# A change to a kernel

A Trainium2 kernel in Tile. Each change is traced through the code before it is run; then its result is given, and at the end why.

## The inputs

From the reference program:

~~~python
D_MODEL = 1024
BATCH = 1
SEQ = 256
DEPTH = 2
DEC_BATCH = 8
DEC_SEQ = 8
PAST_LEN = 1024
PAGE_SIZE = 128
MIX_W = D_MODEL
SSD_W = MIX_W // 2
SSD_HD = 64
SSD_H = SSD_W // SSD_HD
SSD_N = 128
SSD_G = 2
SSD_CONV = 4
SSD_CHUNK = 128
SSD_CONV_DIM = SSD_W + 2 * SSD_G * SSD_N
POOL_W = MIX_W // 4
POOL_WINDOWS = (2, 4, 8, 16)
POOL_GC = POOL_W // len(POOL_WINDOWS)
POOL_KEEP = max(POOL_WINDOWS) - 1
NSA_W = MIX_W // 4
NSA_HD = 64
NSA_H = NSA_W // NSA_HD
CMP_STRIDE = 16
CMP_LEN = 2 * CMP_STRIDE
CMP_HID = 2 * NSA_HD
SLC_BLOCK = 64
N_SELECT = 16
WINDOW = 512
Q_BLOCK = 128
ROPE_DIM = NSA_HD // 4
ROPE_THETA = 500000.0
D_FF = 4 * D_MODEL
FFN_CONV = 3
RMS_EPS = 1e-6
OFF_Z = SSD_W
OFF_XBC = OFF_Z + SSD_CONV_DIM
OFF_DT = OFF_XBC + SSD_H
OFF_POOL = OFF_DT + POOL_W
OFF_Q = OFF_POOL + NSA_W
OFF_KV = OFF_Q + 6 * NSA_HD
IN_W = OFF_KV + 3 * NSA_H
IN_SPLITS = (OFF_Z, OFF_XBC, OFF_DT, OFF_POOL, OFF_Q, OFF_KV)
kernel_name = 'hymba_ssd_pool_nsa_decode_step'
~~~

The reference program's inputs, by name, type and shape:

~~~text
x_prompt: float32 [1, 256, 1024]
x_sample: float32 [8, 8, 1024]
cache_nsa_kv: float32 [2, 80, 128, 4, 64]
page_table: int32 [8, 8]
state_nsa_win: float32 [2, 8, 512, 2, 64]
state_ssd_conv: float32 [2, 8, 3, 1024]
state_ssm: float32 [2, 8, 8, 64, 128]
state_pool: float32 [2, 8, 15, 256]
state_ffn_conv: float32 [2, 8, 2, 4096]
norm_mix_pre: float32 [2, 1024]
w_in: float32 [2, 1024, 2452]
ssd_conv_w: float32 [2, 4, 1024]
ssd_conv_b: float32 [2, 1024]
ssd_dt_bias: float32 [2, 8]
ssd_a_log: float32 [2, 8]
ssd_d: float32 [2, 8]
ssd_norm: float32 [2, 512]
pool_w: float32 [2, 4, 64, 64]
pool_scale: float32 [2, 256]
nsa_pe_k: float32 [2, 32, 64]
nsa_pe_v: float32 [2, 32, 64]
nsa_w1_k: float32 [2, 32, 64, 128]
nsa_w1_v: float32 [2, 32, 64, 128]
nsa_w2_k: float32 [2, 128, 64]
nsa_w2_v: float32 [2, 128, 64]
w_out: float32 [2, 1024, 1024]
norm_mix_post: float32 [2, 1024]
norm_ffn_pre: float32 [2, 1024]
ffn_w_gate: float32 [2, 1024, 4096]
ffn_w_val: float32 [2, 1024, 4096]
ffn_conv_w: float32 [2, 3, 4096]
ffn_conv_b: float32 [2, 4096]
ffn_w_down: float32 [2, 4096, 1024]
norm_ffn_post: float32 [2, 1024]
~~~

## The kernel

This version passes the check below. Parts that the changes do not touch are left out, as marked.

~~~python
import numpy as np
D, T, L = 1024, 320, 2
TOK = [(0, 128), (128, 128), (256, 64)]
NEG = -1.0e30
EPS = 1e-6
_o = 0
for _n, _w in (("ID", 128), ("ONE", 128), ("TRI", 128), ("TRIU", 128), ("TRIS", 64), ("TRIUS", 64), ("GM", 128), ("SEL", 256), ("REP", 192),
               ("CAU", 128), ("CMP", 32), ("HS", 12), ("NEW", 8), ("WOLD", 8), ("COS", 24), ("SIN", 24), ("RW", 2),
               ("IC", 32), ("J1", 14), ("BM", 4)):
    globals()["C_" + _n] = _o
    _o += _w
NCST = _o
V_MPRE, V_MPOST, V_FPRE, V_FPOST, V_CW, V_CB, V_SN, V_PS, V_FW, V_FB, V_D, V_DTB, V_AL = (
    0, 8, 16, 24, 32, 64, 72, 76, 78, 174, 206, 210, 218)
NV = 226
OUTS = {
    "o_y": (128, 8, 320), "o_rows": (2, 128, 3, 384), "o_winold": (2, 8, 504, 128),
    "o_conv": (2, 128, 8, 27), "o_ssp": (2, 128, 512), "o_sss": (2, 128, 8, 512),
    "o_pool": (2, 128, 2, 135), "o_ffn": (2, 128, 32, 18),
}
def constants():
    f = np.float32
# ... lines 23 to 61 left out
def prep(a):
    cc = np.ascontiguousarray
    A = {}
# ... lines 65 to 67 left out
    vec, wg, wd, wna, wnb, w1, w2, pw = [], [], [], [], [], [], [], []
# ... lines 69 to 79 left out
        def group(w):
            g.append(w.reshape(8, 128, 2, 128).transpose(2, 1, 0, 3).reshape(2, 128, 1024))
# ... lines 82 to 132 left out
    rs = rows[:, :64, 2].reshape(L, 8, 8, 6, 64)
# ... lines 134 to 143 left out
def build(ctx, tc, nc, A):
# ... lines 145 to 148 left out
    AF, OP = mybir.ActivationFunctionType, mybir.AluOpType
    X, XY = mybir.AxisListType.X, mybir.AxisListType.XY
    PE, DVE, ACT, POOL, SP = nc.tensor, nc.vector, nc.scalar, nc.gpsimd, nc.sync
    def pool(n, b, **k):
        return ctx.enter_context(tc.tile_pool(name=n, bufs=b, **k))
    one = pool("one", 1)
    raw_p = pool("raw", 3)
    wh_p = pool("wh", 3)
    wl_p = pool("wl", 2)
    xn_p = pool("xn", 1)
    w8_p = pool("w8", 6)
# ... lines 160 to 167 left out
    s2 = pool("s2", 2)
# ... lines 169 to 173 left out
    def n2(shape, name):
        return n2_p.tile(shape, F32, name=name, tag="n2")
    def d2(name):
        return d2_p.tile([128, 512], F32, name=name, tag="d2")
    def tmp(name):
        return tmp_p.tile([128, 455], F32, name=name, tag="tmp")
    def pairs(name, n=2):
        ts = [A_p.tile([128, 2, T], F32, name=name, tag="A") for _ in range(n)]
        return ts, [ts[i // 2][:, i % 2] for i in range(2 * n)]
    def n1(name):
        return n1_p.tile([128, 128], F32, name=name, tag="n1")
    def d1(name, dt=F32):
        return d1_p.tile([128, 256], dt, name=name, tag="d1")
    def io(name, n):
        return io_p.tile([128, 270], F32, name=name, tag="io")[:, :n]
    def nst(name):
        return ns.tile([128, 512], F32, name=name, tag="ns")
    def sdt(name):
        return sd.tile([128, 512], F32, name=name, tag="sd")
    xd = dram.tile([128, 8, T], F32, name="xd")
    def load_x(src):
        ts, x = pairs("x", 4)
        for i in range(4):
            SP.dma_start(ts[i], src[:, 2 * i:2 * i + 2])
        return x
    x = load_x(A["xT"])
    cst = one.tile([128, NCST], F32, name="cst")
    pt = one.tile([1, 64], I32, name="pt")
    ident = cst[:, C_ID:C_ID + 128]
    ones = cst[:, C_ONE:C_ONE + 128]
    def mm(out, l, r, start=True, stop=True):
        return PE.matmul(out, l, r, start=start, stop=stop, skip_group_check=True)
    def transpose(out, in_):
        k = in_.shape[0]
        return PE.transpose(out, in_, ident[:k, :k])
    def tt(eng, out, a, b, op):
        return eng.tensor_tensor(out, a, b, op)
    def samp(ap, w, o, n):
        return ap.rearrange("p (b w) -> p b w", w=w)[:, :, o:o + n]
    def b8(ap):
        return ap.rearrange("p (b q) -> p b q", q=8)
    def hp(a):
        return a.rearrange("p (h d) -> p h d", h=8)
    def rms(S, width):
        ps = sdt("ss")
        for j, (t0, n) in enumerate(TOK):
            mm(ps[:n, j:j + 1], S[:, t0:t0 + n], ones[:, 0:1])
        v = s2.tile([128, 3], F32, name="ms", tag="ms")
        POOL.memset(v, 1.0)
        DVE.tensor_scalar(v[:, 0:2], ps[:, 0:2], 1.0 / width, EPS, op0=OP.mult, op1=OP.add)
        DVE.tensor_scalar(v[:64, 2:3], ps[:64, 2:3], 1.0 / width, EPS, op0=OP.mult, op1=OP.add)
        y = s2.tile([128, 3], F32, name="rs", tag="rs")
        t = s2.tile([128, 3], F32, name="rt", tag="rt")
        DVE.tensor_scalar(y.bitcast(I32), v.bitcast(I32), -0.5, 1597463007.0, op0=OP.mult, op1=OP.add)
        for _ in range(3):
            tt(DVE, t, y, y, OP.mult)
            DVE.scalar_tensor_tensor(t, t, -0.5, v, op0=OP.mult, op1=OP.mult)
            DVE.scalar_tensor_tensor(y, t, 1.5, y, op0=OP.add, op1=OP.mult)
        pb = sdt("rb")
        for j, (t0, n) in enumerate(TOK):
            dg = tmp("dg")[:, :128]
            DVE.tensor_scalar(dg[:n, :n], ident[:n, :n], y[:n, j:j + 1], None, op0=OP.mult)
            mm(pb[:, t0:t0 + n], ones[:n, :], dg[:n, :n])
        rb = s2.tile([128, T], F32, name="rb", tag="rb")
        ACT.activation(rb, pb[:, :T], AF.Copy)
        return y, rb
    def split_into(h, lo, src):
        ACT.activation(h, src, AF.Copy)
        tt(DVE, lo, src, h.bitcast(F32), OP.subtract)
    def wsplit(src, width=1024):
        w = raw_p.tile([128, 1024], F32, name="raw", tag="raw")
        SP.dma_start(w[:, :width], src)
        h = wh_p.tile([128, 1024], F32R, name="wh", tag="wh")
        lo = wl_p.tile([128, 1024], F32R, name="wl", tag="wl")
        split_into(h[:, :width], lo[:, :width], w[:, :width])
        return h, lo
    def mtile(hl, xh, xl, step=128, off=0, slot=0):
        ps = (big, sd, ns)[slot].tile([128, 512], F32, name="mt", tag=("big", "sd", "ns")[slot])
        h, lo = hl
        n = len(xh)
        for k in range(n):
            s = slice(step * k + off, step * k + off + 128)
            mm(ps[:, :T], h[:, s], xh[k], start=k == 0, stop=False)
            mm(ps[:, :T], h[:, s], xl[k], start=False, stop=False)
            mm(ps[:, :T], lo[:, s], xh[k], start=False, stop=k == n - 1)
        return ps
    def sq_acc(S, src, first, eng):
        if first:
            ACT.activation(S, src, AF.Square)
        else:
            q = tmp("sq")[:, :T]
            ACT.activation(q, src, AF.Square)
            tt(eng, S, S, q, OP.add)
    def prenorm(x, wcol, vec, upd):
        xh = xn_p.tile([128, 8, T], F32R, name="xh", tag="xh")
        xl = xn_p.tile([128, 8, T], F32R, name="xl", tag="xl")
        S = s2.tile([128, T], F32, name="S", tag="S")
        for k in range(8):
            if upd is not None:
                upd(x, k)
            w = vec[:, wcol + k:wcol + k + 1]
            ACT.activation(xh[:, k], x[k], AF.Identity, scale=w)
            DVE.scalar_tensor_tensor(xl[:, k], x[k], w, xh[:, k].bitcast(F32), op0=OP.mult, op1=OP.subtract)
            sq_acc(S, x[k], k == 0, POOL if k % 2 else DVE)
        return [xh[:, k] for k in range(8)], [xl[:, k] for k in range(8)], S
    def updater(mixo, w, rb):
        def f(x, k):
            t = tmp("xt")[:, :T]
            DVE.scalar_tensor_tensor(t, mixo[k], w(k), rb, op0=OP.mult, op1=OP.mult)
            tt(POOL if k % 2 else DVE, x[k], x[k], t, OP.add)
        return f
    def gather(l, src, g):
        t = w8_p.tile([128, 16, 128], F32, name="cache", tag="w8")
        with tc.manual_schedule(engines={SP.engine}):
            for i in range(16):
                r = SP.value_load(pt[0:1, 16 * g + i:16 * g + i + 1], min_val=0, max_val=79)
                SP.dma_start(t[:, i], A[src][l, bass.ds(r, 1)].rearrange("o p c -> (o p) c"))
        return t
    def params(l):
        c = SimpleNamespace(l=l)
        c.vec = s2.tile([128, NV], F32, name="vec", tag="vec")
        SP.dma_start(c.vec, A["vec"][l])
        c.V = lambda i: c.vec[:, i:i + 1]
        return c
    def natural(c):
        l = c.l
        c.q2 = [A_p.tile([128, j, 256], F32, name="qn", tag="A") for j in (2, 1)]
        c.qn = [c.q2[0][:, 0], c.q2[0][:, 1], c.q2[1][:, 0]]
        c.gd = s1.tile([128, 3, 20], F32, name="gd", tag="gd")
        c.kvn = s1.tile([128, 3, 384], F32, name="kvn", tag="kvn")
        for t_ in (c.qn[2], c.gd[:, 2], c.kvn[:, 2]):
            POOL.memset(t_[64:128], 0.0)
        rn8 = s1.tile([128, 3], F32, name="rn8", tag="rn8")
        DVE.tensor_scalar(rn8, c.rn, 0.125, None, op0=OP.mult)
        for src, width in (("wna", 276), ("wnb", 384)):
            pss = [nst("nat") for _ in TOK]
            for k in range(8):
                if k % 2 == 0:
                    hh, ll = wsplit(A[src][l][:, k:k + 2].rearrange("p k c -> p (k c)"), 2 * width)
                s = slice((k % 2) * width, (k % 2) * width + width)
                for (t0, n), ps in zip(TOK, pss):
                    mm(ps[:n, :width], c.xh[k][:, t0:t0 + n], hh[:, s], start=k == 0, stop=False)
                    mm(ps[:n, :width], c.xl[k][:, t0:t0 + n], hh[:, s], start=False, stop=False)
                    mm(ps[:n, :width], c.xh[k][:, t0:t0 + n], ll[:, s], start=False, stop=k == 7)
            for j, ((t0, n), ps) in enumerate(zip(TOK, pss)):
                if src == "wna":
                    ACT.activation(c.qn[j][:n], ps[:n, :256], AF.Copy, scale=rn8[:n, j:j + 1])
                    DVE.tensor_scalar(c.gd[:n, j], ps[:n, 256:276], c.rn[:n, j:j + 1], None, op0=OP.mult)
                else:
                    ACT.activation(c.kvn[:n, j], ps[:n, :384], AF.Copy, scale=c.rn[:n, j:j + 1])
    def rope(t, j0, nj, heads, stride):
        co = cst[:, C_COS + 8 * j0:C_COS + 8 * (j0 + nj)].rearrange("p (j d) -> p j d", j=nj)
        si = cst[:, C_SIN + 8 * j0:C_SIN + 8 * (j0 + nj)].rearrange("p (j d) -> p j d", j=nj)
        v = t.rearrange("p j (h s) -> p j h s", s=stride)
# ... lines 328 to 337 left out
    def gates_dt(c):
        c.gt = gt = s1.tile([128, 3, 12], F32, name="gt", tag="gt")
        ACT.activation(gt, c.gd[:, :, 0:12], AF.Exp, scale=-1.0)
        DVE.tensor_scalar(gt, gt, 1.0, None, op0=OP.add)
        DVE.reciprocal(gt, gt)
        sh = [128, 3, 8]
        xd, e_, dn, s_, q_, dt, an = [s1.tile(sh, F32, name=n, tag=n) for n in ("xd", "e_", "dn", "s_", "q_", "dt", "an")]
# ... lines 345 to 348 left out
        DVE.tensor_scalar(dn, e_, 2.0, None, op0=OP.add)
# ... lines 350 to 355 left out
        DVE.scalar_tensor_tensor(dn, dn, 1.0, s_, op0=OP.add, op1=OP.mult)
        DVE.tensor_scalar(xd, xd, 0.0, None, op0=OP.max)
        DVE.scalar_tensor_tensor(dt, dn, 2.0, xd, op0=OP.mult, op1=OP.add)
        ea = s1.tile([128, 8], F32, name="ea", tag="ea")
        ACT.activation(ea, c.vec[:, V_AL:V_AL + 8], AF.Exp)
        DVE.scalar_tensor_tensor(an, dt, -1.0, ea[:, None, :].to_broadcast(sh), op0=OP.mult, op1=OP.mult)
        c.dt, c.an = dt, an
    def xbc(c):
        l, V = c.l, c.V
        _, c.xsT = pairs("xsT")
        _, c.BC = pairs("BC")
        scv = io("scv", 192).rearrange("p (m b k) -> p m b k", m=8, b=8)
        SP.dma_start(scv, A["s_conv"][l])
        ocv = io("ocv", 216).rearrange("p (m k) -> p m k", m=8)
        for m in range(8):
            ps = mtile(wsplit(A["wg"][l, m // 2, m % 2]), c.xh, c.xl)
            ext = tmp("ext")
            es = ext[:, 259:347]
            POOL.memset(ext[:, 0:3], 0.0)
            POOL.tensor_copy(samp(es, 11, 0, 3), scv[:, m])
            tt(DVE, ext[:, 3:259], ps[:, 0:256], c.rb[:, 0:256], OP.mult)
            tt(DVE, samp(es, 11, 3, 8), b8(ps[:, 256:T]), b8(c.rb[:, 256:T]), OP.mult)
            POOL.tensor_copy(ocv[:, m, 0:3], ext[:, 256:259])
            POOL.tensor_copy(ocv[:, m, 3:27].rearrange("p (b k) -> p b k", k=3), samp(es, 11, 8, 3))
            cv = tmp("cv")
            DVE.tensor_scalar(cv[:, 0:344], ext[:, 0:344], V(V_CW + 4 * m), None, op0=OP.mult)
            for k in range(1, 4):
                DVE.scalar_tensor_tensor(cv[:, 0:344], ext[:, k:k + 344], V(V_CW + 4 * m + k), cv[:, 0:344],
                                         op0=OP.mult, op1=OP.add)
            dst = c.xsT[m] if m < 4 else c.BC[m - 4]
            ACT.activation(dst[:, 0:256], cv[:, 0:256], AF.Silu, bias=V(V_CB + m))
            ACT.activation(b8(dst[:, 256:T]), samp(cv[:, 259:347], 11, 0, 8), AF.Silu, bias=V(V_CB + m))
        SP.dma_start(A["o_conv"][l], ocv)
    def zgate(c):
        _, c.sz = pairs("sz")
        for m in range(4):
            ps = mtile(wsplit(A["wg"][c.l, 4 + m // 2, m % 2]), c.xh, c.xl)
            tt(DVE, c.sz[m], ps[:, :T], c.rb, OP.mult)
            ACT.activation(c.sz[m], c.sz[m], AF.Silu)
    def pooling(c):
        l = c.l
        spl = io("spl", 240).rearrange("p (m b k) -> p m b k", m=2, b=8)
        SP.dma_start(spl, A["s_pool"][l])
        opl = io("opl", 270).rearrange("p (m k) -> p m k", m=2)
        ic = cst[:, C_IC:C_IC + 32].rearrange("p (m t) -> p m t", m=2)
        lo_, hi_ = slice(0, 64), slice(64, 128)
        c.pld = []
        for m in range(2):
            ps = mtile(wsplit(A["wg"][l, 6, m]), c.xh, c.xl)
            pex, ua, ub, pld = tmp("pex"), tmp("ua"), tmp("ub"), tmp("pld")
            es = pex[:, 271:455]
            POOL.memset(pex[:, 0:15], 0.0)
            POOL.tensor_copy(samp(es, 23, 0, 15), spl[:, m])
            tt(DVE, pex[:, 15:271], ps[:, 0:256], c.rb[:, 0:256], OP.mult)
            tt(DVE, samp(es, 23, 15, 8), b8(ps[:, 256:T]), b8(c.rb[:, 256:T]), OP.mult)
            POOL.tensor_copy(opl[:, m, 0:15], pex[:, 256:271])
            POOL.tensor_copy(opl[:, m, 15:135].rearrange("p (b k) -> p b k", k=15), samp(es, 23, 8, 15))
            tt(POOL, ua[:, 1:455], pex[:, 1:455], pex[:, 0:454], OP.add)
            if m == 0:
                tt(POOL, ub[hi_, 3:455], ua[hi_, 3:455], ua[hi_, 1:453], OP.add)
            else:
                tt(POOL, ub[:, 3:455], ua[:, 3:455], ua[:, 1:453], OP.add)
                tt(POOL, ua[:, 7:455], ub[:, 7:455], ub[:, 3:451], OP.add)
                tt(POOL, ub[hi_, 15:455], ua[hi_, 15:455], ua[hi_, 7:447], OP.add)
            tt(POOL, ua[lo_, 15:31], ua[lo_, 15:31], ic[lo_, m], OP.mult)
            tt(POOL, ub[hi_, 15:31], ub[hi_, 15:31], ic[hi_, m], OP.mult)
            for r, s in ((lo_, ua), (hi_, ub)):
                rw = cst[r, C_RW + m:C_RW + m + 1]
                DVE.scalar_tensor_tensor(pld[r, 0:256], s[r, 15:271], rw, pex[r, 15:271], op0=OP.mult, op1=OP.subtract)
                DVE.scalar_tensor_tensor(b8(pld[r, 256:T]), samp(s[r, 271:455], 23, 15, 8), rw,
                                         samp(pex[r, 271:455], 23, 15, 8), op0=OP.mult, op1=OP.subtract)
            c.pld.append(pld)
        SP.dma_start(A["o_pool"][l], opl)
    def pool_out(c):
        for m in range(2):
            ps = sdt("pl")
            mm(ps[:, :T], c.w2[:, 160 + 128 * m:288 + 128 * m], c.pld[m][:, :T])
            s = c.V(V_PS + m)
            ACT.activation(c.mh[:, 4 + m], ps[:, :T], AF.Copy, scale=s)
            DVE.scalar_tensor_tensor(c.ml[:, 4 + m], ps[:, :T], s, c.mh[:, 4 + m].bitcast(F32),
                                     op0=OP.mult, op1=OP.subtract)
    CH = [(0, 128, C_TRI, C_TRIU), (128, 128, C_TRI, C_TRIU), (256, 64, C_TRIS, C_TRIUS)]
    def ssd(c):
        l, V, an, dt, xsT, BC = c.l, c.V, c.an, c.dt, c.xsT, c.BC
        ps = sdt("ac")
        acn = s1.tile([128, 3, 16], F32, name="acn", tag="acn")
        POOL.memset(acn[64:128, 2], 0.0)
        for i, (t0, n, tri, triu) in enumerate(CH):
            mm(ps[:n, 16 * i:16 * i + 8], cst[:n, tri:tri + n], an[:n, i])
            mm(ps[:n, 16 * i + 8:16 * i + 16], cst[:n, triu:triu + n], an[:n, i])
        DVE.tensor_copy(acn[:, 0:2], ps[:, 0:32].rearrange("p (c k) -> p c k", c=2))
        DVE.tensor_copy(acn[:64, 2], ps[:64, 32:48])
        dte = s1.tile([128, 3, 8], F32, name="dte", tag="dte")
        ACT.activation(dte, acn[:, :, 8:16], AF.Exp)
        S0 = None
        for i, (t0, n, tri, triu) in enumerate(CH):
            ts = slice(t0, t0 + n)
            Gt = [A_p.tile([128, 4, 128], F32, name="G", tag="A") for _ in range(2)]
            Et = [A_p.tile([128, 4, 128], F32, name="E", tag="A") for _ in range(2)] if i else None
            El = s2.tile([128, 8, 8], F32, name="El", tag="El") if i else None
            for hh in range(2):
                pa = sdt("abc")
                for h in range(4):
                    lh = an[:n, i, 4 * hh + h:4 * hh + h + 1].to_broadcast([n, 128])
                    mm(pa[:, 128 * h:128 * h + n], lh, cst[:n, tri:tri + n])
                for h in range(4):
                    DVE.tensor_scalar(Gt[hh][:n, h, :n], pa[:n, 128 * h:128 * h + n],
                                      acn[:n, i, 4 * hh + h:4 * hh + h + 1], 0.0, op0=OP.subtract, op1=OP.min)
                if i:
                    ACT.activation(Et[hh][:, :, :n], pa.rearrange("p (h s) -> p h s", h=4)[:, :, :n], AF.Exp)
                    POOL.tensor_copy(El[:, 4 * hh:4 * hh + 4, 0:1] if i == 1 else El[:, 4 * hh:4 * hh + 4],
                                     Et[hh][:, :, 127:128] if i == 1 else Et[hh][:, :, 7:64:8])
                ACT.activation(Gt[hh][:n, :, :n], Gt[hh][:n, :, :n], AF.Exp)
            pc = sdt("cb")
            for g in range(2):
                mm(pc[:n, 128 * g:128 * g + n], BC[g][:, ts], BC[2 + g][:, ts])
# ... lines 472 to 480 left out
            xdt = A_p.tile([128, 512], F32, name="xdt", tag="A")
            xde = A_p.tile([128, 512], F32, name="xde", tag="A")
# ... lines 483 to 516 left out
            else:
# ... lines 518 to 521 left out
                for q in range(2):
# ... lines 523 to 525 left out
                    bs = A_p.tile([128, 256], F32R, name="bs", tag="A")
                    ACT.activation(bs[:96], pr[:96, 0:256], AF.Copy)
                    tt(DVE, bs[64:96], pr[64:96, 0:256], bs[64:96].bitcast(F32), OP.subtract)
                    pr = sdt("rx_")
                    mm(pr[:96], rep, xde[:64])
                    xs = A_p.tile([128, 512], F32R, name="xs", tag="A")
                    ACT.activation(xs[:96], pr[:96], AF.Copy)
                    tt(DVE, xs[32:64], pr[32:64], xs[32:64].bitcast(F32), OP.subtract)
                    h0 = []
                    ph = sdt("yoh")
                    for j in range(4):
                        h = d2("h0")
                        h0.append(h)
                        SP.dma_start(h, A["s_ssm"][l][:, 4 * q + j])
                        for g in range(2):
                            mm(ph[32 * j:32 * j + 32, 256 * g:256 * g + 256],
                               csp[:, g, 8 * (4 * q + j):8 * (4 * q + j) + 32], h[:, 256 * g:256 * g + 256])
                        bm = d1("bm", F32R)[:96]
                        DVE.tensor_scalar(bm, bs[:96].bitcast(F32), cst[:96, C_BM + j:C_BM + j + 1], None, op0=OP.mult)
                        pn = sdt("sn")
                        for g in range(2):
                            mm(pn[:, 256 * g:256 * g + 256], bm[:, 128 * g:128 * g + 128], xs[:96, 256 * g:256 * g + 256])
                        hn = d2("hn")
                        tt(POOL, hp(hn), hp(h), El[:, :, 4 * q + j:4 * q + j + 1].to_broadcast([128, 8, 64]), OP.mult)
                        tt(DVE, hn, hn, pn, OP.add)
                        SP.dma_start(A["o_sss"][l][:, 4 * q + j], hn)
                    yo = d2("yo")
                    ACT.activation(yo, ph, AF.Copy)
                    py = sdt("yot")
                    for m in range(4):
                        transpose(py[:, 128 * m:128 * m + 128], yo[:, 128 * m:128 * m + 128])
                    yof = d1("yof")[:, :128].rearrange("p (m t) -> p m t", m=4)
                    sl = slice(256 + 32 * q, 288 + 32 * q)
                    for hf in range(2):
                        r = slice(64 * hf, 64 * hf + 64)
                        for k in range(2):
                            pv = py[r, 256 * k:256 * k + 256].rearrange("p (m j i) -> p m j i", m=2, j=4)[:, :, :, 0:8]
                            ev = Et[k][r, hf::2, 32 * q:32 * q + 32]
                            tt(DVE, yof[r, 2 * k:2 * k + 2].rearrange("p m (j i) -> p m j i", i=8), pv,
                               ev.rearrange("p m (j i) -> p m j i", i=8), OP.mult)
                    for m in range(4):
                        tt(POOL, xsT[m][:, sl], xsT[m][:, sl], yof[:, m], OP.add)
    def ssd_norm(c):
        ys = c.xsT
        S = s2.tile([128, T], F32, name="S", tag="S")
        for m in range(4):
            tt(POOL, ys[m], ys[m], c.sz[m], OP.mult)
            sq_acc(S, ys[m], m == 0, DVE)
        _, rs = rms(S, 512)
        for m in range(4):
            DVE.scalar_tensor_tensor(ys[m], ys[m], c.V(V_SN + m), rs, op0=OP.mult, op1=OP.mult)
            split_into(c.mh[:, m], c.ml[:, m], ys[m])
    def load_w1(c):
        c.w2 = s1.tile([128, 416], F32, name="w2", tag="w2")
        SP.dma_start(c.w2, A["w2"][c.l])
        ck = s1.tile([128, 4, 80], F32, name="ckT", tag="ckT")
        c.ckT = [ck[0:64], ck[64:128]]
        c.cvb = [s1.tile([80, 4, 64], F32, name="cvb", tag=f"cvb{g}") for g in range(2)]
        c.w1 = []
        for kv in range(2):
            w = w8_p.tile([128, 16, 128], F32, name="w1", tag="w8")
            SP.dma_start(w, A["w1"][c.l, kv].rearrange("p (k c) -> p k c", k=16))
            c.w1.append(w)
    def enc_bias(c):
        c.hb = s1.tile([128, 2], F32, name="hb", tag="hb")
        ps = nst("hb")
        for kv in range(2):
            for kk in range(16):
                o = 128 + 16 * kv + kk
                mm(ps[:, kv:kv + 1], c.w1[kv][:, kk], c.w2[:, o:o + 1], start=kk == 0, stop=kk == 15)
        DVE.tensor_copy(c.hb, ps[:, 0:2])
    def compress(c, units, chs=None):
        l = c.l
        for gg in units:
            g, b0 = gg // 2, 2 * (gg % 2)
            ch = chs.pop(0) if chs else gather(l, "ccmp", gg)
            chv = ch.rearrange("p a c -> p (a c)").rearrange("p (b c s) -> p b c s", b=2, s=16)
            hT = n2([128, 512], "hT")[:, :320].rearrange("p (v b c) -> p v b c", v=2, b=2)
            POOL.memset(hT, 0.0)
            for kv in range(2):
                ps = nst("cs")
                pv = ps[:, 0:126].rearrange("p (b c) -> p b c", b=2)
                for kk in range(16):
                    hi, k8 = kk // 8, kk % 8
                    mm(pv, c.w1[kv][:, kk], chv[:, :, hi:hi + 63, 2 * k8 + kv], start=kk == 0, stop=kk == 15)
                ACT.activation(hT[:, kv, :, 8:71], pv, AF.Gelu_apprx_tanh, bias=c.hb[:, kv:kv + 1])
            ps = nst("cks")
            r = slice(64 * g, 64 * g + 64)
            mm(ps[r, 0:160], c.w2[:, 0:64], hT[:, 0].rearrange("p b c -> p (b c)"))
            ACT.activation(c.ckT[g][:, b0:b0 + 2].rearrange("p b c -> p (b c)"), ps[r, 0:160], AF.Copy)
            ps = nst("cvs")
            for b in range(2):
                mm(ps[:80, 64 * b:64 * b + 64], hT[:, 1, b], c.w2[:, 64:128])
            ACT.activation(c.cvb[g][:, b0:b0 + 2].rearrange("p b c -> p (b c)"), ps[:80, 0:128], AF.Copy)
    def nsa_prep(c):
        l, kvn, qn = c.l, c.kvn, c.qn
        pcl = n2([128, 2, 8, 16], "pcl")
        c.KT = KT = s1.tile([64, 528], F32, name="KT", tag="KT")
# ... lines 624 to 656 left out
        ps = nst("ckp")
        mm(ps[:64, 0:16], c.w2[:, 0:64], hc[:, 0, 0:16])
        DVE.tensor_copy(KT[:, 256:272], ps[:64, 0:16])
        ps = nst("cvp")
# ... lines 661 to 663 left out
        c.cvd = s1.tile([128, 4, 64], F32, name="cvd", tag="cvd")
# ... lines 665 to 668 left out
        c.qsT = s1.tile([128, 8, 4, 8], F32, name="qsT", tag="qsT")
        ps = nst("qsT")
# ... lines 671 to 674 left out
        c.nT = A_p.tile([128, 2, T], F32, name="nT", tag="A")
# ... lines 676 to 688 left out
    def prompt_scores(c, qt):
        nb = qt + 1
        Sx = w8_p.tile([128, 4, 512], F32, name="Sx", tag="w8")
# ... lines 692 to 707 left out
        nm = s2.tile([128, 3, 4], F32, name="nm", tag="nm")
        sx = s2.tile([128, 3, 4], F32, name="sx", tag="sx")
# ... lines 710 to 733 left out
    def prompt_out(c, qt):
        kvn, nb, Sx, Pc = c.kvn, qt + 1, c.Sx[qt], c.Pc[qt]
        ps = nst("pct")
# ... lines 737 to 739 left out
        with tc.manual_schedule(engines={PE.engine}):
# ... lines 741 to 744 left out
            for h in range(4):
# ... lines 746 to 749 left out
                PT = n2([128, 512], "PT")
# ... lines 751 to 760 left out
    def sample_load(c, g):
        c.ws[g] = [wv_p.tile([128, 4, 256], F32, name=n, tag=n) for n in ("wk", "wv")]
        for kv in range(2):
            SP.dma_start(c.ws[g][kv], A["wst"][c.l, kv][:, 4 * g:4 * g + 4])
        c.sl[g] = []
        for t in [gather(c.l, "cslc", 2 * g + i) for i in range(2)]:
            c.sl[g] += [t[:, 0:8], t[:, 8:16]]
    def sample_scores(c, g):
        l, qsT, ws, sl = c.l, c.qsT, c.ws[g], c.sl[g]
        Ps = c.Ps[g] = w8_p.tile([128, 1616], F32, name="Ps", tag="w8")
        pC, pD = nst("sC"), nst("sD")
        o = [slice(32 * b, 32 * b + 32) for b in range(4)]
        B = range(4)
# ... lines 774 to 780 left out
        nm = s2.tile([128, 3], F32, name="nms", tag="nms")
        sx = s2.tile([128, 3], F32, name="sxs", tag="sxs")
# ... lines 783 to 786 left out
        imp = s2.tile([128, 14], F32, name="imp", tag="imp")
# ... lines 788 to 792 left out
        mn = s2.tile([128, 2], F32, name="mn", tag="mn")
        sj = s2.tile([128, 16], F32, name="sj", tag="sj")
# ... lines 795 to 812 left out
        pg = nst("gs")
        mm(pg[:, 0:12], cst[:64, C_SEL + 128 * g:C_SEL + 128 * g + 128], c.gt[:64, 2])
        gs = s1.tile([128, 12], F32, name="gs", tag="gs")
        gr = s1.tile([128, 3], F32, name="gr", tag="gr")
# ... lines 817 to 826 left out
    def sample_out(c, g):
        Ps, ws, sl = c.Ps[g], c.ws[g], c.sl[g]
        o = [slice(32 * b, 32 * b + 32) for b in range(4)]
        B = range(4)
        srcs = [Ps[:, 128 * a:128 * a + 128] for a in range(8)] + [Ps[:, 1104 + 128 * k:1232 + 128 * k] for k in range(4)]
        srcs += [Ps[:, 1024:1104]]
        pO = nst("Os")
        for i0 in range(0, 13, 4):
            ps = nst("pTs")
            PT = n2([128, 4, 128], "PT")
            cnt = min(4, 13 - i0)
            rows = 128 if i0 < 12 else 80
            for i in range(cnt):
                transpose(ps[:rows, 128 * i:128 * i + 128], srcs[i0 + i])
            v = ps[:rows, 0:128 * cnt].rearrange("p (i r) -> p i r", r=128)
            if i0 % 8:
                ACT.activation(PT[:rows, 0:cnt], v, AF.Copy)
            else:
                DVE.tensor_copy(PT[:rows, 0:cnt], v)
            for i in range(i0, i0 + cnt):
                for b in B:
                    if 8 <= i < 12:
                        v, r = ws[1][:, b, 64 * (i - 8):64 * (i - 8) + 64], 128
                    elif i < 8:
                        v, r = sl[b][:, i, 64:128], 128
                    else:
                        v, r = c.cvb[g][:, b], 80
                    mm(pO[o[b], 0:64], PT[:r, i - i0, o[b]], v, start=i == 0, stop=i == 12)
        os_ = n1("os_").rearrange("p (a d) -> p a d", a=2)
        ACT.activation(os_, pO[:, None, 0:64].to_broadcast([128, 2, 64]), AF.Copy)
        ps = nst("oT")
        transpose(ps[:, 0:128], os_.rearrange("p a d -> p (a d)"))
        t0 = 256 + 32 * g
        for hf in range(2):
            r = slice(64 * hf, 64 * hf + 64)
            DVE.tensor_copy(c.nT[r, :, t0:t0 + 32].rearrange("p m (b q) -> p m b q", q=8),
                            ps[r, 0:128].rearrange("p (b h q) -> p h b q", b=4, h=4)[:, hf::2])
    def out_proj(c):
        mhk, mlk = [c.mh[:, k] for k in KO], [c.ml[:, k] for k in KO]
        _, mixo = pairs("mixo", 4)
        S = s2.tile([128, T], F32, name="S", tag="S")
        for m in range(8):
            ps = mtile(wsplit(A["wg"][c.l, 7 + m // 2, m % 2]), mhk, mlk)
            ACT.activation(mixo[m], ps[:, :T], AF.Copy)
            sq_acc(S, ps[:, :T], m == 0, DVE)
        _, rb = rms(S, D)
        return updater(mixo, lambda k: c.V(V_MPOST + k), rb)
    def ffn(c, x, upd):
        l, V = c.l, c.V
        xh, xl, S = prenorm(x, V_FPRE, c.vec, upd)
        _, rb = rms(S, D)
        _, fo = pairs("fo", 4)
        acts = []
        def gate_val(m, sff, off):
            pg = mtile(wsplit(A["wg"][l, 11 + m, 0]), xh, xl, slot=ROT[2 * m % 8])
            ext = tmp("fext")
            es = ext[:, 258:338]
            POOL.memset(ext[:, 0:2], 0.0)
            POOL.tensor_copy(samp(es, 10, 0, 2), sff[:, m % 8])
            tt(DVE, ext[:, 2:258], pg[:, 0:256], rb[:, 0:256], OP.mult)
            tt(DVE, samp(es, 10, 2, 8), b8(pg[:, 256:T]), b8(rb[:, 256:T]), OP.mult)
            POOL.tensor_copy(off[:, m % 8, 0:2], ext[:, 256:258])
            POOL.tensor_copy(off[:, m % 8, 2:18].rearrange("p (b k) -> p b k", k=2), samp(es, 10, 8, 2))
            cv = tmp("fc")
            ACT.activation(cv[:, 0:336], ext[:, 0:336], AF.Identity, scale=V(V_FW + 3 * m), bias=V(V_FB + m))
            for k in (1, 2):
                DVE.scalar_tensor_tensor(cv[:, 0:336], ext[:, k:k + 336], V(V_FW + 3 * m + k), cv[:, 0:336],
                                         op0=OP.mult, op1=OP.add)
            ACT.activation(cv[:, 0:336], cv[:, 0:336], AF.Gelu_apprx_tanh)
            pv = mtile(wsplit(A["wg"][l, 11 + m, 1]), xh, xl, slot=ROT[(2 * m + 1) % 8])
            a = tmp("fa")[:, :T]
            tt(DVE, a, pv[:, :T], rb, OP.mult)
            tt(POOL, a[:, 0:256], a[:, 0:256], cv[:, 0:256], OP.mult)
            tt(POOL, b8(a[:, 256:T]), b8(a[:, 256:T]), samp(cv[:, 258:338], 10, 0, 8), OP.mult)
            hl = A_p.tile([128, 2, T], F32R, name="act", tag="A")
            split_into(hl[:, 0], hl[:, 1], a)
            acts.append((hl[:, 0], hl[:, 1]))
        S2 = s2.tile([128, T], F32, name="S", tag="S")
        def down(q):
            ks = acts[4 * q:4 * q + 4]
            for mg in range(4):
                hl = wsplit(A["wd"][l, 4 * q + mg])
                for m in (2 * mg, 2 * mg + 1):
                    ps = mtile(hl, [a[0] for a in ks], [a[1] for a in ks], 256, 128 * (m % 2), ROT[m])
                    if q == 0:
                        ACT.activation(fo[m], ps[:, :T], AF.Copy)
                    else:
                        tt(DVE, fo[m], fo[m], ps[:, :T], OP.add)
                    if q == 7:
                        sq_acc(S2, fo[m], m == 0, DVE)
        for q in range(9):
            if q < 8:
                if q % 2 == 0:
                    sff = io("sff", 128).rearrange("p (m b k) -> p m b k", m=8, b=8)
                    SP.dma_start(sff, A["s_ffn"][l][:, 4 * q:4 * q + 8])
                    off = io("off", 144).rearrange("p (m k) -> p m k", m=8)
                for i in range(4):
                    gate_val(4 * q + i, sff, off)
                if q % 2:
                    SP.dma_start(A["o_ffn"][l][:, 4 * q - 4:4 * q + 4], off)
            if q:
                down(q - 1)
        _, rb = rms(S2, D)
        return updater(fo, lambda k: V(V_FPOST + k), rb)
    KO = (4, 5, 6, 7, 0, 1, 2, 3)
    ROT = (0, 1, 2, 0, 1, 2, 1, 2)
    upd = None
    c = params(0)
    for l in range(L):
        c.xh, c.xl, S = prenorm(x, V_MPRE, c.vec, upd)
        if l == 0:
            SP.dma_start(cst, A["cst"])
        else:
            for k in range(8):
                SP.dma_start(xd[:, k], x[k])
        c.rn, c.rb = rms(S, D)
        c.Sx, c.Pc, c.Ps, c.ws, c.sl = [], [], {}, {}, {}
        natural(c)
        rope(c.q2[0], 0, 2, 4, 64)
        rope(c.q2[1], 2, 1, 4, 64)
        rope(c.kvn, 0, 3, 3, 128)
        SP.dma_start(A["o_rows"][l], c.kvn)
        gates_dt(c)
        if l == 0:
            SP.dma_start(pt, A["pt"])
            load_w1(c)
            enc_bias(c)
# ... lines 954 to 968 left out
            sample_out(c, 1)
        else:
            nsa_prep(c)
            new_rows(c)
# ... lines 973 to 977 left out
            prompt_out(c, 1)
            sample_load(c, 1)
            sample_scores(c, 1)
            sample_out(c, 0)
            sample_out(c, 1)
            xbc(c)
        ssd(c)
        zgate(c)
        pooling(c)
        c.mh = xn_p.tile([128, 8, T], F32R, name="mh", tag="xh")
        c.ml = xn_p.tile([128, 8, T], F32R, name="ml", tag="xl")
        pool_out(c)
        for m in range(2):
            split_into(c.mh[:, 6 + m], c.ml[:, 6 + m], c.nT[:, m])
        ssd_norm(c)
        SP.dma_start(A["o_winold"][l], A["wnat"][l][:, 8:512])
        upd = out_proj(c)
        x = load_x(xd if l else A["xT"])
        if l + 1 < L:
            n = params(l + 1)
            load_w1(n)
            enc_bias(n)
            compress(n, (0, 1))
        upd = ffn(c, x, upd)
        if l + 1 < L:
            compress(n, (2, 3))
            c = n
    for k in range(8):
        upd(x, k)
        SP.dma_start(A["o_y"][:, k], x[k])
def kernel(**inputs):
    from contextlib import ExitStack
# ... lines 1010 to 1012 left out
    from concourse.bass_utils import run_bass_kernel_spmd
    nc = bacc.Bacc("TRN2", target_bir_lowering=False, num_devices=1)
    arrays = prep(inputs)
    A = {n: nc.dram_tensor(n, v.shape, mybir.dt.from_np(v.dtype), kind="ExternalInput").ap() for n, v in arrays.items()}
    A.update({n: nc.dram_tensor(n, s, mybir.dt.float32, kind="ExternalOutput").ap() for n, s in OUTS.items()})
# ... lines 1018 to 1020 left out
    r = run_bass_kernel_spmd(nc, [arrays], core_ids=[0])
    return post(r.results[0])
~~~

## The check

Each version is built for the chip and then run in the instruction-level simulator with its race detector on. The run must end, and the outputs must be finite and agree with the reference within bounds. A version can fail by a data race, a semaphore race, a deadlock, NaN or inf, wrong values, a read of memory that it has not written, or a refusal by the build. The simulator fills memory that was never written with NaN and refuses most reads of bytes that still belong to an earlier tile. Tile gives a tile its slot at its first write; tiles of one tag take their slots in the order in which the code first writes them, while other ready work may be reordered; a deadlock over slots is found when the kernel is built.

## Change 1, to the kernel above

~~~diff
--- before.py
+++ after.py
@@ -214,10 +214,14 @@
         return ap.rearrange("p (b q) -> p b q", q=8)
     def hp(a):
         return a.rearrange("p (h d) -> p h d", h=8)
+    def ssum(ps, S, first=True, last=True):
+        for j, (t0, n) in enumerate(TOK):
+            mm(ps[:n, j:j + 1], S[:, t0:t0 + n], ones[:, 0:1], start=first, stop=last)
     def rms(S, width):
-        ps = sdt("ss")
-        for j, (t0, n) in enumerate(TOK):
-            mm(ps[:n, j:j + 1], S[:, t0:t0 + n], ones[:, 0:1])
+        ps = S
+        if S.shape[1] == T:
+            ps = sdt("ss")
+            ssum(ps, S)
         v = s2.tile([128, 3], F32, name="ms", tag="ms")
         POOL.memset(v, 1.0)
         DVE.tensor_scalar(v[:, 0:2], ps[:, 0:2], 1.0 / width, EPS, op0=OP.mult, op1=OP.add)
@@ -231,28 +235,30 @@
             DVE.scalar_tensor_tensor(y, t, 1.5, y, op0=OP.add, op1=OP.mult)
         pb = sdt("rb")
         for j, (t0, n) in enumerate(TOK):
-            dg = tmp("dg")[:, :128]
-            DVE.tensor_scalar(dg[:n, :n], ident[:n, :n], y[:n, j:j + 1], None, op0=OP.mult)
-            mm(pb[:, t0:t0 + n], ones[:n, :], dg[:n, :n])
+            mm(pb[:, t0:t0 + n], y[:n, j:j + 1].to_broadcast([n, 128]), ident[:n, :n])
         rb = s2.tile([128, T], F32, name="rb", tag="rb")
         ACT.activation(rb, pb[:, :T], AF.Copy)
         return y, rb
     def split_into(h, lo, src):
         ACT.activation(h, src, AF.Copy)
         tt(DVE, lo, src, h.bitcast(F32), OP.subtract)
-    def wsplit(src, width=1024):
+    def wsplit(src, width=1024, ahead=False):
         w = raw_p.tile([128, 1024], F32, name="raw", tag="raw")
         SP.dma_start(w[:, :width], src)
-        h = wh_p.tile([128, 1024], F32R, name="wh", tag="wh")
-        lo = wl_p.tile([128, 1024], F32R, name="wl", tag="wl")
+        if ahead:
+            t = w8_p.tile([128, 2, 1024], F32R, name="wa", tag="w8")
+            h, lo = t[:, 0], t[:, 1]
+        else:
+            h = wh_p.tile([128, 1024], F32R, name="wh", tag="wh")
+            lo = wl_p.tile([128, 1024], F32R, name="wl", tag="wl")
         split_into(h[:, :width], lo[:, :width], w[:, :width])
         return h, lo
-    def mtile(hl, xh, xl, step=128, off=0, slot=0):
+    def mtile(hl, xh, xl, step=128, off=0, slot=0, k0=0):
         ps = (big, sd, ns)[slot].tile([128, 512], F32, name="mt", tag=("big", "sd", "ns")[slot])
         h, lo = hl
         n = len(xh)
         for k in range(n):
-            s = slice(step * k + off, step * k + off + 128)
+            s = slice(step * (k0 + k) + off, step * (k0 + k) + off + 128)
             mm(ps[:, :T], h[:, s], xh[k], start=k == 0, stop=False)
             mm(ps[:, :T], h[:, s], xl[k], start=False, stop=False)
             mm(ps[:, :T], lo[:, s], xh[k], start=False, stop=k == n - 1)
@@ -267,20 +273,22 @@
     def prenorm(x, wcol, vec, upd):
         xh = xn_p.tile([128, 8, T], F32R, name="xh", tag="xh")
         xl = xn_p.tile([128, 8, T], F32R, name="xl", tag="xl")
-        S = s2.tile([128, T], F32, name="S", tag="S")
+        ps = sdt("ss")
         for k in range(8):
             if upd is not None:
                 upd(x, k)
             w = vec[:, wcol + k:wcol + k + 1]
             ACT.activation(xh[:, k], x[k], AF.Identity, scale=w)
             DVE.scalar_tensor_tensor(xl[:, k], x[k], w, xh[:, k].bitcast(F32), op0=OP.mult, op1=OP.subtract)
-            sq_acc(S, x[k], k == 0, POOL if k % 2 else DVE)
-        return [xh[:, k] for k in range(8)], [xl[:, k] for k in range(8)], S
+            q = tmp("sq")[:, :T]
+            ACT.activation(q, x[k], AF.Square)
+            ssum(ps, q, k == 0, k == 7)
+        return [xh[:, k] for k in range(8)], [xl[:, k] for k in range(8)], ps
     def updater(mixo, w, rb):
         def f(x, k):
             t = tmp("xt")[:, :T]
             DVE.scalar_tensor_tensor(t, mixo[k], w(k), rb, op0=OP.mult, op1=OP.mult)
-            tt(POOL if k % 2 else DVE, x[k], x[k], t, OP.add)
+            tt(POOL, x[k], x[k], t, OP.add)
         return f
     def gather(l, src, g):
         t = w8_p.tile([128, 16, 128], F32, name="cache", tag="w8")
@@ -399,10 +407,10 @@
         opl = io("opl", 270).rearrange("p (m k) -> p m k", m=2)
         ic = cst[:, C_IC:C_IC + 32].rearrange("p (m t) -> p m t", m=2)
         lo_, hi_ = slice(0, 64), slice(64, 128)
-        c.pld = []
+        _, c.pld = pairs("pld", 1)
         for m in range(2):
             ps = mtile(wsplit(A["wg"][l, 6, m]), c.xh, c.xl)
-            pex, ua, ub, pld = tmp("pex"), tmp("ua"), tmp("ub"), tmp("pld")
+            pex, ua, ub, pld = tmp("pex"), tmp("ua"), tmp("ub"), c.pld[m]
             es = pex[:, 271:455]
             POOL.memset(pex[:, 0:15], 0.0)
             POOL.tensor_copy(samp(es, 23, 0, 15), spl[:, m])
@@ -424,12 +432,11 @@
                 DVE.scalar_tensor_tensor(pld[r, 0:256], s[r, 15:271], rw, pex[r, 15:271], op0=OP.mult, op1=OP.subtract)
                 DVE.scalar_tensor_tensor(b8(pld[r, 256:T]), samp(s[r, 271:455], 23, 15, 8), rw,
                                          samp(pex[r, 271:455], 23, 15, 8), op0=OP.mult, op1=OP.subtract)
-            c.pld.append(pld)
         SP.dma_start(A["o_pool"][l], opl)
     def pool_out(c):
         for m in range(2):
             ps = sdt("pl")
-            mm(ps[:, :T], c.w2[:, 160 + 128 * m:288 + 128 * m], c.pld[m][:, :T])
+            mm(ps[:, :T], c.w2[:, 160 + 128 * m:288 + 128 * m], c.pld[m])
             s = c.V(V_PS + m)
             ACT.activation(c.mh[:, 4 + m], ps[:, :T], AF.Copy, scale=s)
             DVE.scalar_tensor_tensor(c.ml[:, 4 + m], ps[:, :T], s, c.mh[:, 4 + m].bitcast(F32),
@@ -564,17 +571,17 @@
                             tt(DVE, yof[r, 2 * k:2 * k + 2].rearrange("p m (j i) -> p m j i", i=8), pv,
                                ev.rearrange("p m (j i) -> p m j i", i=8), OP.mult)
                     for m in range(4):
-                        tt(POOL, xsT[m][:, sl], xsT[m][:, sl], yof[:, m], OP.add)
+                        tt(DVE, xsT[m][:, sl], xsT[m][:, sl], yof[:, m], OP.add)
     def ssd_norm(c):
         ys = c.xsT
         S = s2.tile([128, T], F32, name="S", tag="S")
         for m in range(4):
-            tt(POOL, ys[m], ys[m], c.sz[m], OP.mult)
+            tt(DVE, ys[m], ys[m], c.sz[m], OP.mult)
+            w = c.V(V_SN + m)
+            ACT.activation(c.mh[:, m], ys[m], AF.Identity, scale=w)
+            DVE.scalar_tensor_tensor(c.ml[:, m], ys[m], w, c.mh[:, m].bitcast(F32), op0=OP.mult, op1=OP.subtract)
             sq_acc(S, ys[m], m == 0, DVE)
-        _, rs = rms(S, 512)
-        for m in range(4):
-            DVE.scalar_tensor_tensor(ys[m], ys[m], c.V(V_SN + m), rs, op0=OP.mult, op1=OP.mult)
-            split_into(c.mh[:, m], c.ml[:, m], ys[m])
+        return rms(S, 512)[1]
     def load_w1(c):
         c.w2 = s1.tile([128, 416], F32, name="w2", tag="w2")
         SP.dma_start(c.w2, A["w2"][c.l])
@@ -861,14 +868,17 @@
             r = slice(64 * hf, 64 * hf + 64)
             DVE.tensor_copy(c.nT[r, :, t0:t0 + 32].rearrange("p m (b q) -> p m b q", q=8),
                             ps[r, 0:128].rearrange("p (b h q) -> p h b q", b=4, h=4)[:, hf::2])
-    def out_proj(c):
-        mhk, mlk = [c.mh[:, k] for k in KO], [c.ml[:, k] for k in KO]
+    def out_proj(c, rs):
+        hk, lk = [c.mh[:, k] for k in KO], [c.ml[:, k] for k in KO]
         _, mixo = pairs("mixo", 4)
         S = s2.tile([128, T], F32, name="S", tag="S")
         for m in range(8):
-            ps = mtile(wsplit(A["wg"][c.l, 7 + m // 2, m % 2]), mhk, mlk)
-            ACT.activation(mixo[m], ps[:, :T], AF.Copy)
-            sq_acc(S, ps[:, :T], m == 0, DVE)
+            hl = wsplit(A["wg"][c.l, 7 + m // 2, m % 2])
+            pn = mtile(hl, hk[:4], lk[:4], slot=2 - m % 2)
+            pd = mtile(hl, hk[4:], lk[4:], slot=1 + m % 2, k0=4)
+            tt(DVE, mixo[m], pd[:, :T], rs, OP.mult)
+            tt(DVE, mixo[m], mixo[m], pn[:, :T], OP.add)
+            sq_acc(S, mixo[m], m == 0, DVE)
         _, rb = rms(S, D)
         return updater(mixo, lambda k: c.V(V_MPOST + k), rb)
     def ffn(c, x, upd):
@@ -878,7 +888,7 @@
         _, fo = pairs("fo", 4)
         acts = []
         def gate_val(m, sff, off):
-            pg = mtile(wsplit(A["wg"][l, 11 + m, 0]), xh, xl, slot=ROT[2 * m % 8])
+            pg = mtile(wsplit(A["wg"][l, 11 + m, 0], ahead=m == 1), xh, xl, slot=ROT[2 * m % 8])
             ext = tmp("fext")
             es = ext[:, 258:338]
             POOL.memset(ext[:, 0:2], 0.0)
@@ -893,7 +903,7 @@
                 DVE.scalar_tensor_tensor(cv[:, 0:336], ext[:, k:k + 336], V(V_FW + 3 * m + k), cv[:, 0:336],
                                          op0=OP.mult, op1=OP.add)
             ACT.activation(cv[:, 0:336], cv[:, 0:336], AF.Gelu_apprx_tanh)
-            pv = mtile(wsplit(A["wg"][l, 11 + m, 1]), xh, xl, slot=ROT[(2 * m + 1) % 8])
+            pv = mtile(wsplit(A["wg"][l, 11 + m, 1], ahead=m == 1), xh, xl, slot=ROT[(2 * m + 1) % 8])
             a = tmp("fa")[:, :T]
             tt(DVE, a, pv[:, :T], rb, OP.mult)
             tt(POOL, a[:, 0:256], a[:, 0:256], cv[:, 0:256], OP.mult)
@@ -916,6 +926,7 @@
                         sq_acc(S2, fo[m], m == 0, DVE)
         for q in range(9):
             if q < 8:
+                SP.dma_start(A["o_winold"][l, q], A["wnat"][l, q, 8:512])
                 if q % 2 == 0:
                     sff = io("sff", 128).rearrange("p (m b k) -> p m b k", m=8, b=8)
                     SP.dma_start(sff, A["s_ffn"][l][:, 4 * q:4 * q + 8])
@@ -981,17 +992,16 @@
             sample_out(c, 0)
             sample_out(c, 1)
             xbc(c)
+        pooling(c)
         ssd(c)
         zgate(c)
-        pooling(c)
         c.mh = xn_p.tile([128, 8, T], F32R, name="mh", tag="xh")
         c.ml = xn_p.tile([128, 8, T], F32R, name="ml", tag="xl")
         pool_out(c)
         for m in range(2):
             split_into(c.mh[:, 6 + m], c.ml[:, 6 + m], c.nT[:, m])
-        ssd_norm(c)
-        SP.dma_start(A["o_winold"][l], A["wnat"][l][:, 8:512])
-        upd = out_proj(c)
+        rs = ssd_norm(c)
+        upd = out_proj(c, rs)
         x = load_x(xd if l else A["xT"])
         if l + 1 < L:
             n = params(l + 1)
~~~

### Trace

1. Hunks in order.
- `ssum` is new: three one-column matmuls into `ps[:n, j:j+1]`, stationary `S`, moving `ones[:, 0:1]`, with start and stop passed in.
- `rms` takes either an SBUF sum `S` (width T) or a ready PSUM tile.
- `rms` broadcast: `dg` goes; `y[:n, j:j+1].to_broadcast([n, 128])` becomes stationary and `ident[:n, :n]` moving, into `pb`.
- `wsplit(ahead=)`: `h` and `lo` may come from one tile of tag "w8".
- `mtile(k0=)`: offset of the weight slices.
- `prenorm`: `S` in SBUF is replaced by `ps = sdt("ss")`, fed by `ssum(ps, q, k == 0, k == 7)`.
- `updater`: the add is always on POOL.
- `pooling`: `pld` moves from tag "tmp" to tag "A", and the call moves ahead of `ssd`.
- `pool_out`: the operand is `c.pld[m]`.
- `ssd` tail: POOL to DVE.
- `ssd_norm`: splits before normalising and returns `rs`.
- `out_proj`: two half contractions, the second multiplied by `rs`.
- `gate_val`: `ahead=m == 1`.
- `ffn`: `o_winold` is written in eight pieces.

2. `rms` dispatch. Does `S.shape[1] == T` pick the right branch? T is 320. The S tiles of `ssd_norm`, `out_proj` and `ffn` (`S2`) are [128, 320], so `ssum` runs with its defaults. The `prenorm` result is the `sdt` tile [128, 512], and 512 differs from 320, so it is used as it is. The DVE reads `ps[:, 0:2]` and `ps[:64, 2:3]`, each one PSUM input. The dispatch is sound.

3. Broadcast in `rms`. Out[m, s] = sum over k of y[k] * ident[k, s] = y[s] for every m. For j=2, n=64, the output is `pb[:, 256:320]`. All 128 output partitions are written, since the stationary has 128 columns. A zero-step stationary is the form `lh` in `ssd` has too, and it is an SBUF operand. The values agree with the old `dg` product.

4. `prenorm` at l=0: who writes `ones` before the first read? `ones = cst[:, C_ONE:C_ONE + 128]`, and `cst = one.tile([128, NCST], F32, name="cst")` only names the tile. The main loop traces, for l=0:
`c.xh, c.xl, S = prenorm(x, V_MPRE, c.vec, upd)`, then `if l == 0: SP.dma_start(cst, A["cst"])`.
In the old code `prenorm` touched only `x`, `vec`, `xh`, `xl`, `S` and a temporary; the first use of `ones` was in `rms(S, D)`, after that DMA. Now the trip k=0 runs `ssum(ps, q, True, False)`, whose first matmul is `mm(ps[:128, 0:1], q[:, 0:128], ones[:, 0:1], ...)`.

5. Could another printed line fill `cst` earlier? Between the tile() call and the loop there are `pt`, slices of `cst`, function definitions, `CH`, `KO`, `ROT`, `upd = None` and `c = params(0)`. `params` loads only `vec`. The left-out lines 145 to 173 stand before the `cst` line, so they cannot write it. The diff does not move the `cst` DMA. Thus k=0 to 7, with three matmuls each, make 24 reads of column C_ONE with no earlier writer.

6. Could scheduling save it? Dependencies follow the traced order: a read followed by a write is a WAR pair, so the DMA must come after the matmuls rather than before them. Tile also gives `cst` its slot at the first write, which is that DMA, so the reads precede the slot itself. No schedule turns them into reads of loaded constants. Whether it shows when the accesses are traced or when the simulator meets NaN bytes, it is a read of unwritten memory.

7. Accumulation in `ssum` across k, taken on its own. The three columns share one bank. The Trainium skill's PSUM page says a first matmul with the start flag clears the written-bits of the whole 2 KiB bank on the quadrants it writes. At k=0: j=0 sets column 0 on quadrants 0 to 3; j=1 clears the bank and sets column 1; j=2 (n=64) clears quadrants 0 and 1 and sets column 2 there. At k=1 with start False: column 0 finds clear bits everywhere and overwrites, losing the k=0 sum. Column 1 overwrites on partitions 0 to 63 and adds on 64 to 127. Column 2 adds. At k=4 and k=7 all add. So tokens 0 to 191 lack the squares of x[0], about one eighth of the sum; the reciprocal root comes out some 7% too large. This is a second fault, in finite values, at every `prenorm`. The passing code's interleaved groups in `sample_out` use separate quadrants `o[b]`, and `natural` uses separate tiles, so they do not meet this.

8. `ssum` in the other `rms` calls: each column is one start-and-stop matmul, so cleared bits of a finished column lose no data. That is harmless.

9. `wsplit(ahead=True)`: [128, 2, 1024] F32R is 8192 bytes per partition, equal to the cache tile of 16*128*4. `t[:, 0]` and `t[:, 1]` are [128, 1024], and `h[:, s]` slices work. Only m=1 takes two of the six slots. In `ffn` at l=0 the `w1` pair of `n` holds two more, which leaves room.

10. `out_proj`. `hk[:4]` are chunks 4 to 7 (pool and NSA) with weight slices 0 to 3; `hk[4:]` are chunks 0 to 3 with `k0=4`, slices 4 to 7. This is the old pairing. `rs` is per token column and commutes with the contraction; `V_SN` is applied as the scale of `mh` and `ml`. For m=0, `pn` uses "ns" and `pd` uses "sd"; m=1 swaps them. Each DVE op has a single PSUM input.

11. `pooling` before `ssd`: it reads `c.xh`, `c.xl`, `c.rb` and `cst`, all written by then. `pairs("pld", 1)` gives one [128, 2, 320] tile with two views, and both row halves are written. It stays on tag "A" until `pool_out`; the size of `A_p` and parts of `ssd` are left out, so slot pressure there is not settled by the printed lines.

12. `o_winold[l, q]` for q=0 to 7 is [504, 128], matching `A["wnat"][l, q, 8:512]` with 504 rows. All eight pieces are covered and disjoint. The POOL and DVE swaps in `updater` and `ssd` touch SBUF operands only.

13. Weighing. The read of `ones` before the `cst` load is met by the first statistics matmul of layer 0 and is certain on every schedule. The cleared written-bits fault also holds on every schedule, but its wrong number would appear only once valid constants were read. Slot pressure on "A" is merely possible. The forecast is a failure as a read of memory never written.

Verdict before the run: it reads memory that it has not written, or goes out of bounds (chance of passing: 3 in 100).

### Result

The version read memory that it had not written, or went out of bounds.

~~~text
RuntimeError: Attempt to read data for sbuf tensor cst_123 (id: 10) accessed memory that's uninitialized
~~~

## Trying a fix

Step 4 found it: `cst_123` in the message is the `cst` tile, read through `ones` by `ssum` in layer 0's `prenorm` before its load. Loading it first keeps the streamed sums. Step 7's lost sums need mending too: only j=0 may start.

~~~diff
--- before.py
+++ after.py
@@ -217,5 +217,5 @@
     def ssum(ps, S, first=True, last=True):
         for j, (t0, n) in enumerate(TOK):
-            mm(ps[:n, j:j + 1], S[:, t0:t0 + n], ones[:, 0:1], start=first, stop=last)
+            mm(ps[:n, j:j + 1], S[:, t0:t0 + n], ones[:, 0:1], start=first and j == 0, stop=last)
     def rms(S, width):
         ps = S
@@ -945,8 +945,8 @@
     c = params(0)
     for l in range(L):
-        c.xh, c.xl, S = prenorm(x, V_MPRE, c.vec, upd)
         if l == 0:
             SP.dma_start(cst, A["cst"])
-        else:
+        c.xh, c.xl, S = prenorm(x, V_MPRE, c.vec, upd)
+        if l:
             for k in range(8):
                 SP.dma_start(xd[:, k], x[k])
~~~

The constants now have a writer ahead of all 24 reads, and layer 1 still saves `x` after its update. The j=0 matmul covers 128 partitions, so its start clears the bank on all four quadrants; columns 1 and 2 then overwrite at k=0 and add afterwards. No tile is added. The remaining risk is a fault hidden so far, such as the longer life of `pld` on tag "A", whose pool size is left out. A pass is likely. Chance of passing: 84 in 100.

The patched version passed the check.

The run confirms that the patched version passes the check; it was not run on a chip. It cures both faults. The load mend was never run without the start-flag mend, so no run shows the lost sums by themselves. The first sum matmul now waits for the whole `cst` load, though it needs only `ones[:, 0:1]`. The hoisted `pooling` was not tested alone.

## Why change 1 failed

The deciding rule is that a read traced before the first write of its bytes gets unwritten bytes; it comes from the code and the message. Before the change `prenorm` read no constant and summed into an SBUF `S`, so the first use of `ones`, in `rms(S, D)`, came after the load. A chip would be harmed too: the sums would multiply by whatever SBUF held (not run).

The trace in hindsight. The forecast was right, and steps 4 to 6 decided it.

Step 7's second fault is real by the PSUM page's rule, though the failing run did not show it: the missing eighth gives 1/sqrt(7/8), about 1.07. The patched version does not have it, since only its first matmul clears the bank.

Step 11 rested on left-out lines (the size of `A_p`, parts of `ssd`). The patched version keeps the hoisted `pooling`, and its build settles the slot doubt. Step 12's source shape rests on the unseen `prep`; the pass bears it out.

To carry over. When a helper that runs before a constant's load gains a read of that constant, find the load in traced order for the first loop trip. When several columns of one bank accumulate in interleaved groups, check which start flags clear the others' written-bits.
